# A change to a kernel

A Trainium2 kernel in raw Bass. Each change is traced through the code before it is run; then its result is given, and at the end why.

## The inputs

From the reference program:

~~~python
D_MODEL = 1024
BATCH = 1
SEQ = 256
DEPTH = 2
MEM_LEN = 256
HEAD_DIM = 64
ROPE_THETA = 10000.0
NORM_EPS = 1e-6
BLOCK = 128
SWA_HEADS = 8
SWA_KV_HEADS = 2
SWA_WINDOW = 128
MLA_HEADS = 8
MLA_Q_RANK = 384
MLA_KV_RANK = 256
MLA_NOPE_DIM = 64
MLA_ROPE_DIM = 32
MLA_V_DIM = 64
A_Q = SWA_HEADS * HEAD_DIM
A_KV = SWA_KV_HEADS * HEAD_DIM
EVEN_IN = A_Q + 2 * A_KV + MLA_Q_RANK + MLA_KV_RANK + MLA_ROPE_DIM
EVEN_SPLITS = [A_Q, A_Q + A_KV, A_Q + 2 * A_KV, A_Q + 2 * A_KV + MLA_Q_RANK,
               A_Q + 2 * A_KV + MLA_Q_RANK + MLA_KV_RANK]
EVEN_OUT = SWA_HEADS * HEAD_DIM + MLA_HEADS * MLA_V_DIM
DIL_HEADS = D_MODEL // HEAD_DIM
DIL_PATTERNS = ((128, 1), (512, 4), (2048, 16))
X_HEADS = 4
X_HEAD_DIM = 128
FFN_HIDDEN = -(-8 * D_MODEL // (3 * 256)) * 256
GRID_W = 64
CTX_LEN = 256
EPS = 1e-6
POOL_WINDOWS = (2, 4, 8, 16)
POOL_GROUPS = 4
POOL_GROUP_DIM = D_MODEL // 16
POOL_WIDTH = POOL_GROUPS * POOL_GROUP_DIM
SGU_CHUNK = 128
SGU_HEADS = 4
NA_KH = 8
def setup_inputs(seed=0):
    out = dict(first_inputs(seed))
    for name, value in second_inputs(seed + 1).items():
        if name != "x":
            out[name + "_2"] = value
    return out
def setup_inputs(seed=0):
    import zlib
    import numpy as np
    out = dict(_drawn_inputs(seed))
    spreads = {}
    factors = {'l0_mix_norm': 8.0,
     'l0_sinks': 7.463,
     'l0_q_norm': 8.0,
     'l0_kv_norm': 8.0,
     'l0_x_norm': 8.0,
     'l0_mem_norm': 8.0,
     'l0_ffn_norm': 6.231,
     'l1_mix_norm': 8.0,
     'l1_x_norm': 8.0,
     'l1_mem_norm': 8.0,
     'l1_ffn_norm': 6.571,
     'ctx_2': 21.48,
     'pool_scale_2': 2.708,
     'na_rpb_2': 7.528,
     'c_ctx_2': 8.0}
    for name, (base, spread) in spreads.items():
        noise = np.random.default_rng([zlib.crc32(name.encode()), seed]).standard_normal(out[name].shape)
        drawn = base * np.exp(spread * noise) if base else spread * noise
        out[name] = jnp.asarray(drawn.astype(out[name].dtype))
    for name, factor in factors.items():
        out[name] = (out[name] * factor).astype(out[name].dtype)
    return out
~~~

## The kernel

This version passes the check below. Parts that the changes do not touch are left out, as marked.

~~~python
from contextlib import ExitStack
import numpy as np
import concourse.bass as bass
from concourse import mybir
F32 = mybir.dt.float32
F32R = mybir.dt.float32r
I32 = mybir.dt.int32
ACT = mybir.ActivationFunctionType
ALU = mybir.AluOpType
AX = mybir.AxisListType
P = 128
D = 1024
KD = D // P
S = 256
NB = S // P
NEG = -1.0e30
EPS = 1e-6
SWA_H, MLA_H, DIL_H, X_H, NA_H = 8, 8, 16, 4, 8
FFN1 = 2816
FFN2 = 4096
BANK = 512
SLOT = 2048
NRAW = 2
# ... lines 24 to 35 stand in the diff
         ("final_g_2", 8)]
VEC_B = [("c_2", 8), ("c_ctx_2", 8), ("b_mod_2", 96), ("pool_scale_2", 4)]
def vec_columns():
    col = {}
    for base, vecs in ((0, VEC_A), (128, VEC_B)):
        at = base
        for name, rows in vecs:
            col[name] = at
            at += rows
        assert at - base <= 128
    return col
def constants():
    c = np.zeros((P, NCONST), np.float32)
    def put(name, a):
        lo, hi = CONST_COLS[name]
        c[:, lo:hi] = a
    put("ident", np.eye(P))
    put("ones", 1.0)
    rot64 = np.zeros((P, P))
    for h in range(2):
        for j in range(32):
            rot64[h * 64 + j, h * 64 + 32 + j] = -1.0
            rot64[h * 64 + 32 + j, h * 64 + j] = 1.0
    put("rot64", rot64.T)
    rot_mla = np.zeros((P, P))
    for j in range(16):
        rot_mla[64 + j, 80 + j] = -1.0
        rot_mla[80 + j, 64 + j] = 1.0
    put("rot_mla", rot_mla.T)
    rot_axial = np.zeros((P, P))
    for j in range(64):
        rot_axial[2 * j, 2 * j + 1] = -1.0
        rot_axial[2 * j + 1, 2 * j] = 1.0
    put("rot_axial", rot_axial.T)
# ... lines 70 to 72 left out
    put("window", np.tile(np.where(inside, 0.0, NEG), (2, 4)))
# ... lines 74 to 79 left out
    put("cos_axial", np.cos(ang))
    put("sin_axial", np.sin(ang))
    inv32 = (np.float32(10000.0) ** (-np.arange(0, 64, 2, dtype=np.float32) / np.float32(64))).astype(np.float32)
    put("freq64", np.tile(inv32, 4)[:, None])
# ... lines 84 to 86 left out
    put("freq_mla", f)
    spread = np.zeros((P, 4, P))
# ... lines 89 to 92 left out
def masks():
# ... lines 94 to 98 left out
    for window, dil in ((128, 1), (512, 4), (2048, 16)):
# ... lines 100 to 112 left out
def build(nc, A, out):
    vcol = vec_columns()
    ctx = ExitStack()
    with ctx:
        def sb(name, shape, dt=F32):
            return ctx.enter_context(nc.sbuf_tensor(name, shape, dt))
        def sem(name):
            return ctx.enter_context(nc.semaphore(name))
        XC = sb("resid", [P, KD, 2 * S])
        AT = sb("normed", [P, 2, KD, 2 * S], F32R)
# ... lines 123 to 126 left out
        WK = sb("work", [P, 6400])
        BIAS = sb("bias", [P, NB, NA_H, S])
        MASK = sb("mask", [P, 3 * BANK])
        CST = sb("cst", [P, NCONST])
        ROPE = sb("rope", [P, 4, S])
        SM = sb("scores", [P, 4, BANK])
        RSTD = sb("rstd", [P, 2 * S])
        PT = sb("probs_t", [P, 2, 2, BANK])
        VEC = sb("vec", [P, 256])
# ... lines 136 to 138 left out
        SINK = sb("sink", [P, 2, SWA_H])
        STAT = sb("stat", [P, 6, 8])
        EPSC = sb("eps", [P, 1])
        BN = sb("bn", [P, 4, 10])
        PSACC = [ctx.enter_context(nc.psum_tensor(f"acc{i}", [P, BANK], F32)) for i in range(4)]
# ... lines 144 to 146 left out
        SCRATCH = VEC[:, 117:128]
        SKEW = nc.dram_tensor("skew", [2, 120, 64, 127], F32, kind="Internal").ap()
        def const(name, rows=P):
            lo, hi = CONST_COLS[name]
            return CST[0:rows, lo:hi]
        ident, ones = const("ident"), const("ones")
# ... lines 153 to 162 left out
        TMP = view(PT, 2 * BANK, (2, BANK))
# ... lines 164 to 174 left out
        at_pair = Pair(AT[:, 0], AT[:, 1])
        nat = [wk(2048 * i, NB, D) for i in range(3)]
        raw_vec = wk(6144, 2, P)
        memt = view(BIAS, 2048, (KD, S))
# ... lines 179 to 193 left out
        sq1 = wk(4352, KD, S)
        sq_x = view(BIAS, 0, (KD, S))
# ... lines 196 to 217 left out
        def part(src, base, n, at=0):
# ... lines 219 to 316 left out
        for at, i in enumerate(landing):
# ... lines 318 to 321 left out
        none = bass.AP(tensor=SILC[:].tensor, offset=31, ap=[[KD * 32, P], [0, S]])
        def two_blocks(q, k, mask, v, dst, dv, h, sink=None, past=False):
            lo = 64 * (h % 2) if dv == 64 else 0
            masks = [none, none] if mask is None else [mask[:, 0:P] if past else mask[:, 0:S], mask[:, S:2 * S]]
            rows = [(0, 0, P if past else S, masks[0]), (1, S, S, masks[1])]
# ... lines 327 to 332 left out
            return dict(scores=[(q[:, 0:P], k[:, 0:P] if past else k, 0), (q[:, P:S], k, S)], rows=rows, nq=2,
                        turns=turns, sums=sums, at=(lo, dv, 0), sink=sink, first=P if past else S,
                        dst=dst if dv == P or h % 2 == 1 else None)
        causal, swa, dil = (MASK[:, BANK * i:BANK * (i + 1)] for i in range(3))
        swa_tasks = [two_blocks(halves(q_t(4, S), h, 0, S), swa_k[64 * (h % 2):64 * (h % 2) + 64, h // 4, :],
                                swa, [va[:, b, 64 * (h // 4):64 * (h // 4) + 64] for b in range(NB)],
                                ot.tiles(h // 2, h // 2 + 1), 64, h, sink=h, past=True) for h in range(SWA_H)]
# ... lines 340 to 348 left out
        def na_tasks(l):
            T = 2 * S if l == 0 else S
            q, k = q_t(4, T), k_t(4, 2 * S)
            def one_block(h, b):
                qb = halves(q, h, P * b, P * b + P)
                return dict(scores=[(qb, halves(k, h, S * i, S * i + S), S * i) for i in range(2)],
                            rows=[(0, S, S, none), (0, 0, S, BIAS[:, b, h, :])], nq=1,
# ... lines 356 to 365 left out
        def lots_before(tasks):
            return [sum(t["dst"] is not None for t in tasks[:i]) for i in range(len(tasks) + 1)]
        out_banks = {}
        def out_bank(first, lot):
            return out_banks[first][lot % len(out_banks[first])]
        def prob_slots(tasks):
# ... lines 372 to 377 stand in the diff
        w_full = [sem(f"w_full{i}") for i in range(NRAW)]
        w_high = sem("w_high_done")
        w_low = sem("w_low_done")
        w_free = sem("w_free")
        rows_copied = sem("rows_copied")
        cols_full = sem("cols_full")
        cols_free = sem("cols_free")
        acc_full = sem("acc_full")
        acc_free = [sem(f"acc_free{i}") for i in range(4)]
# ... lines 387 to 390 left out
        sq_done = sem("sq_done")
# ... lines 392 to 433 left out
        def table(t, row):
            def f(like):
                a = t(row)
                return bass.AP(tensor=a.tensor, offset=a.offset + like.start_partition() * a.ap[0][0],
                               ap=[[a.ap[0][0], like.shape[0]], [0, like.shape[1]], [1, S]])
            return f
        sin64, cos64, sin_mla, cos_mla = (table(lambda i: ROPE[:, i, :], i) for i in range(4))
        sin_axial, cos_axial = table(const, "sin_axial"), table(const, "cos_axial")
        swa_raw = [q_t(4, S)[:, 2 * i:2 * i + 2, :] for i in range(2)] + [swa_k]
# ... lines 443 to 446 left out
            per = BANK // T
            return [dst.tiles(k, min(k + per, nt)) for k in range(0, nt, per)]
        def lead_chunks(dst):
            return [dst.tiles(0, 1), dst.tiles(1, 2)] + [dst.tiles(k, k + 2) for k in range(2, KD, 2)]
        def norm_chunks(T):
# ... lines 452 to 458 stand in the diff
                  "pair": 0, "rope": 0, "spread": 0}
            mm = nc.tensor.matmul
            waited = [0]
            def go():
                fence(pe, st)
            def take(kt, n, base=0):
# ... lines 465 to 469 left out
                return view(WH, SLOT * (s % NSPLIT), (SLOT,)), view(WL, SLOT * (s % NSPLIT), (SLOT,))
# ... lines 471 to 474 left out
            def bank():
                g = st["acc"]
                st["acc"] += 1
                if g >= 4:
                    pe.wait_ge(acc_free[g % 4], g // 4)
# ... lines 480 to 484 left out
            def product(dst, triples):
                n = len(triples)
                for i, ((lh, ll), (rh, rl)) in enumerate(triples):
# ... lines 488 to 491 left out
            def arriving(groups, ready):
                kt = len(groups[0][0][1])
                for k in range(kt):
                    need(ready(k))
                    for outs in groups:
                        for j, (dst, triples) in enumerate(outs):
# ... lines 498 to 503 left out
            def groups_of(groups, ready):
                if ready is None:
# ... lines 506 to 529 left out
            def project(n, src, T=S, ready=None, m=2, kt=KD):
                for i in range(n):
                    turned(grid(take(kt, m * P), kt, m * P), [P * j for j in range(m)], src, kt, T,
                           ready=ready if i == 0 else None)
                    used()
# ... lines 535 to 571 left out
            def mean_square(sq, nt, T):
                b, w = bank(), T // 4
                for k in range(nt):
                    st["sq"] += 1
                    pe.wait_ge(sq_done, st["sq"])
                    for j in range(4):
                        ins = mm(b[32 * j:32 * j + 32, 0:w], ones[:, 0:32], sq[:, k, w * j:w * j + w],
                                 start=k == 0, stop=k == nt - 1)
                ins.then_inc(acc_full, 1)
            def spread(T, at=0):
                w, sel = T // 4, const("spread")
                st["spread"] += 1
                pe.wait_ge(root_done, st["spread"])
# ... lines 585 to 588 left out
            def copied(g):
                pe.wait_ge(acc_free[g % 4], g // 4 + 1)
# ... lines 591 to 601 left out
            def attention(tasks, mods=0, lead=None, tail=None, keys=None, ropes=None, late=None):
# ... lines 603 to 642 left out
                pe.wait_ge(rope_done, turned_by if ropes is None else ropes)
# ... lines 644 to 646 left out
                cols, rows, spare = (PSACC[(st["acc"] + i) % 4] for i in (1, 2, 3))
                out_banks[first] = [PSO, spare, rows, PSS[0]] if pairs == 2 else [PSO, spare]
                part = None
                for j in range(pairs + 2):
# ... lines 651 to 664 left out
                    if j == pairs + 1 and tail is not None:
# ... lines 666 to 670 left out
                    if 0 < j <= mods:
                        modulate((rows, rows), cols)
                all_columns()
                if part is not None:
# ... lines 675 to 701 left out
            def turn_in(src):
                for j in range(4):
                    b = bank()
                    for i in range(2):
                        for t in range(NB):
                            ins = nc.tensor.transpose(b[:, (2 * i + t) * P:(2 * i + t + 1) * P],
                                                      src[:, t, P * (2 * j + i):P * (2 * j + i + 1)], ident)
                    ins.then_inc(acc_full, 1)
            def by_head_tile(n):
                base = st["store"] - n
                return lambda k: base + k + 1
            pe.wait_ge(first_in, 16 * FIRST)
            b = bank()
            nc.tensor.transpose(b[:, 0:117], raw_vec[0:117, 0, :], ident[0:117, 0:117])
            nc.tensor.transpose(b[:, 128:244], raw_vec[0:116, 1, :], ident[0:116, 0:116]).then_inc(acc_full, 1)
# ... lines 717 to 727 stand in the diff
                    spread(S)
                ready = by_tile(S)
# ... lines 730 to 739 stand in the diff
                        c = slice(P * t, P * t + P)
                        product(b[:, c], [((AT[:, 0, k, c], AT[:, 1, k, c]), (wh[:, k, 0:P], wl[:, k, 0:P]))
                                          for k in range(KD)])
                    product(b[0:96, S:2 * S], [((wh[:, k, 64:160], wl[:, k, 64:160]),
                                                (AT[:, 0, k, 0:S], AT[:, 1, k, 0:S])) for k in range(KD)])\
                        .then_inc(acc_full, 1)
                    used()
                    project(1, at_pair)
                    project(1, at_pair, m=1)
                    project(1, at_pair)
# ... lines 750 to 755 stand in the diff
                    need(st["store"])
                    turned(grid(take(3, 576), 3, 576), [96 * h for h in range(6)], cqn, 3, S, M=96)
                    used()
                    turned(grid(take(3, 192), 3, 192), [0, 96], cqn, 3, S, M=96)
                    used()
                    heads = lambda x, k: x[:, k, :].rearrange("p (h d) -> p h d", h=8)[:, :, 64:128]
                    def mla_lead():
                        wh, wl = w = grid(take(2, 1024), 2, 1024)
                        turned(w, [P * h for h in range(8)], ckvn, 2, S)
                        rotate(mla_raw, const("rot_mla"), "mla", st["acc"] - 5)
# ... lines 766 to 772 left out
                    attention(swa_tasks + mla_tasks, MODS, lead=mla_lead, tail=heads_product, late=SWA_H // 2)
                else:
                    for i in range(9):
                        if i < 8:
                            project(1, at_pair, ready=ready if i == 0 else None)
                        else:
                            values(1)
                        if i:
                            rotate(dil_raw[i - 1:i], const("rot64"), "dil", st["acc"] - 2 - (i > 1))
                    values(2)
                    attention(dil_tasks, MODS, lead=lambda: values(1), tail=heads_product)
                pe.wait_ge(cols_free, st["pair"])
                project(3, ot)
                project(1, at_pair.tokens(S, 2 * S))
                mean_square(sq1, KD, S)
                project(1, at_pair.tokens(S, 2 * S))
                spread(S)
                values(1, blocks=(2, 3))
                project(2, at_pair, ready=by_tile(S))
                attention(x_tasks, lead=lambda: values(1, blocks=(2, 3)), keys=st["acc"] - 2)
                project(2, ot, m=4, kt=4, ready=by_head_tile(4))
                mean_square(sq1, KD, S)
                spread(S)
# ... lines 796 to 798 left out
                for kind, c in ffn_turns:
                    tiles = FFN_CHUNKS[c][1]
                    if kind == "in":
                        project(tiles, at_pair, ready=ready)
# ... lines 803 to 811 left out
            for l in range(2):
# ... lines 813 to 835 left out
                for s in range(T // S):
                    g0 = st["acc"] - T // S
                    pe.wait_ge(acc_free[g0 % 4], g0 // 4 + 1)
# ... lines 839 to 923 left out
        def _(pool):
            st = {"phase": 0, "rot": 0, "task": 0, "acc": 0}
            go = lambda: fence(pool, st)
            nc.gpsimd.memset(EPSC[:], EPS).then_inc(pad_zero, 1)
            nc.gpsimd.memset(SILC[:], 0.0).then_inc(pad_zero, 1)
            def skew():
# ... lines 930 to 932 left out
                for l in range(2):
                    pool.dma_start(lines[:, l, 48:79],
                                   A["na_rpb_2"][l].rearrange("h r c -> (h r) c")).then_inc(skew_w, 16)
                pool.wait_ge(skew_w, 32)
                for i in range(16):
                    pool.wait_ge(w_low, ffn_split[0] + 2 * i)
                    l, j = i // 8, i % 8
                    src = bass.AP(tensor=WK[:].tensor, offset=127 * l, ap=[[6400, 120], [0, 8], [1, 127]])
                    pool.dma_start(SKEW[l][:, 8 * j:8 * j + 8, :], src).then_inc(skew_w, 16)
            def rope(raw, cosv, name):
                for g, r in zip(rotated[name], raw):
                    pool.wait_ge(acc_full, g + 1)
                    nc.gpsimd.tensor_tensor(r, r, cosv(r), ALU.mult).then_inc(rot_done, 1)
                    st["rot"] += 1
                    pool.wait_ge(rot_done, st["rot"])
            def attention(tasks, lead=None):
                slots, first = prob_slots(tasks), st["task"]
                for n, t in enumerate(tasks):
                    if n == 2 and lead is not None:
                        lead()
                    pool.wait_ge(inv_done, first + n + 1)
                    p = slots[n % len(slots)][:, 0:t["first"]]
                    nc.gpsimd.tensor_scalar(p, p, STAT[:, n % len(slots), 6:7], None, ALU.mult).then_inc(p_done, 1)
                st["task"] += len(tasks)
            def bias(l):
                if l == 0:
                    pool.wait_ge(skew_w, 16 * 18)
                for r in range(4):
                    for i in range(4):
                        src = bass.AP(tensor=SKEW.tensor, offset=(l * 120 + i + 7 - r) * 64 * 127 + 63,
                                      ap=[[126, 64], [15 * 64 * 127, NA_H], [1, 64]])
                        dst = BIAS[64 * (r % 2):64 * (r % 2) + 64, r // 2, :, 64 * i:64 * i + 64]
                        pool.dma_start(dst, src).then_inc(bias_in, 16)
                pool.wait_ge(bias_in, 16 * 16 * (l + 1))
                win = const("window")
                every = bass.AP(tensor=win.tensor, offset=win.offset, ap=[list(win.ap[0]), [0, NB * NA_H], [1, S]])
                flat = view(BIAS, 0, (NB * NA_H, S))
                nc.gpsimd.tensor_tensor(flat, flat, every, ALU.add).then_inc(bias_done, 1)
            rope(swa_raw, cos64, "swa")
            attention(swa_tasks + mla_tasks, lead=lambda: rope(mla_raw, cos_mla, "mla"))
# ... lines 973 to 978 left out
            for l in range(2):
# ... lines 980 to 983 left out
                rope(na_raw(2 * S if l == 0 else S), cos_axial, f"na{l}")
                attention(na_tasks(l))
            go()
        @block.scalar
        def _(act):
            st = {"phase": 0, "chain": 0, "acc": 0, "task": 0, "sig": 0, "split": 0, "store": 0, "res": [], "lot": 0,
# ... lines 990 to 1004 stand in the diff
                st["acc"] += 1
                act.wait_ge(acc_full, g + 1)
                return PSACC[g % 4], acc_free[g % 4]
            def split(n=1):
                for _ in range(n):
                    s = st["split"]
                    if s >= len(split_ids):
                        return
                    st["split"] += 1
                    u = split_ids[s]
                    act.wait_ge(w_full[slot_of[u]], landed[u])
                    if s >= NSPLIT:
                        act.wait_ge(*split_free[s - NSPLIT])
                    nw = order[u][1]
                    nc.scalar.activation(WH[:, s % NSPLIT, 0:nw], RAW[:, slot_of[u], 0:nw], ACT.Copy)\
                        .then_inc(w_high, 1)
            def copy_out(dst, src=lambda b: b[:, 0:BANK], scale=1.0):
                b, free = bank()
                nc.scalar.activation(dst, src(b), ACT.Copy, scale=scale).then_inc(free, 1)
            def residual(n):
                st["res"] = list(range(st["acc"], st["acc"] + n))
                st["acc"] += n
            def squares(src, sq, nt, T, res=False):
                nc.scalar.activation(SCRATCH[:, st["roots"] % 11:st["roots"] % 11 + 1], EPSC[:], ACT.Sqrt)
                st["roots"] += 1
                for k in range(nt):
                    if res:
                        g = st["res"][k * len(st["res"]) // nt]
                        act.wait_ge(acc_free[g % 4], g // 4 + 1)
                    nc.scalar.activation(sq[:, k, 0:T], src[:, k, 0:T], ACT.Square).then_inc(sq_done, 1)
            def residual_squares(units, sq, T):
                nc.scalar.activation(SCRATCH[:, st["roots"] % 11:st["roots"] % 11 + 1], EPSC[:], ACT.Sqrt)
                st["roots"] += 1
                n = KD * T // BANK
                for u in range(units):
                    if u < units - 1:
                        split()
                    for i in range(n * u // units, n * (u + 1) // units):
                        g = st["acc"] + i
                        act.wait_ge(acc_free[g % 4], g // 4 + 1)
                        for k in range(KD * i // n, KD * (i + 1) // n):
                            nc.scalar.activation(sq[:, k, 0:T], XC[:, k, 0:T], ACT.Square).then_inc(sq_done, 1)
                st["acc"] += n
            def root(nt, T, at=0):
                b, free = bank()
                w = T // 4
                nc.scalar.activation(RSTD[:, at:at + w], b[:, 0:w], ACT.Sqrt, scale=1.0 / (nt * P),
                                     bias=EPSC[:]).then_inc(free, 1)
            def tmp_like(i, d):
                return view(PT, BANK * (2 + i % 2), tuple(d.shape[1:]))
            def highs(dsts, ready=None):
                for d in dsts:
                    i = st["store"]
                    st["store"] += 1
                    if ready is None:
                        st["val"] = st.get("val", 0) + 1
                        act.wait_ge(val_done, st["val"])
                    else:
                        act.wait_ge(*ready)
                    nc.scalar.activation(d.high, tmp_like(i, d.high), ACT.Copy).then_inc(high_done, 1)
# ... lines 1065 to 1081 left out
            shape2 = shape(2)
            def attention(tasks, mods=0, lead=None):
                first, pairs = st["task"], len(tasks) // 2
                rows = st["pair"]
                lots, slots = lots_before(tasks), prob_slots(tasks)
                def exps(n):
                    t = tasks[n]
                    act.wait_ge(max_done, first + n + 1)
                    stat = STAT[:, n % len(slots), :]
# ... lines 1091 to 1095 left out
                    if t["sink"] is not None:
                        ins = nc.scalar.activation(stat[:, 2:4], stat[:, 0:2], ACT.Exp,
                                                   bias=SINK[:, 0, t["sink"]:t["sink"] + 1])
# ... lines 1099 to 1106 left out
                def output(n):
                    d = tasks[n]["dst"]
                    if d is not None:
# ... lines 1110 to 1113 left out
                for j in range(pairs + 2):
                    for e in range(2):
# ... lines 1116 to 1119 left out
                        if mods and e == 0:
                            modulation_rows(rows + min(max(j - 1, 0), mods) // 2)
                    if j == 0 and lead is not None:
                        lead()
# ... lines 1124 to 1129 left out
                    p = st["pair"]
                    st["pair"] += 1
                    act.wait_ge(w_free, 2 * p + 2)
                    nc.scalar.activation(RSTD[:], pair_bank[p][:], ACT.Copy).then_inc(rows_copied, 1)
            def turned_in(dst):
                st["res"] = list(range(st["acc"], st["acc"] + 4))
# ... lines 1136 to 1154 stand in the diff
                    split()
                    highs(norm_chunks(S))
# ... lines 1157 to 1172 stand in the diff
                    split()
                    copy_out(ckv, shape2)
                    split()
                    c = vcol["c_2"]
                    nc.scalar.activation(SILC[:, :, 0:2].rearrange("p k s -> p s k"),
                                         VEC[:, c:c + 16].rearrange("p (s k) -> p s k", s=2), ACT.Silu)
                    act.wait_ge(angles, 1)
                    nc.scalar.activation(ROPE[:], ROPE[:], ACT.Sin)
                    act.drain().then_inc(chain["act"], 1)
                    act.wait_ge(chain["act"], 1)
                    squares(cq, sq_cq, 3, S)
                    squares(ckv, sq_ckv, 2, S)
# ... lines 1185 to 1187 left out
                    highs(chunks(cqn, 3, S) + chunks(ckvn, 2, S))
                    for i in range(3):
                        copy_out(mq[0:96, 2 * i:2 * i + 2, :], lambda b: shape2(b)[0:96], 96 ** -0.5)
                    split()
                    copy_out(mq[0:96, 6:8, :], lambda b: shape2(b)[0:96], 96 ** -0.5)
                    split()
                    def mla_lead():
                        for i in range(4):
                            copy_out(mk[0:64, 2 * i:2 * i + 2, :], lambda b: shape2(b)[0:64])
                        st["acc"] += 5
                        for i in range(NB):
                            copy_out(mv[:, i, :])
                        split()
                    attention(swa_tasks + mla_tasks, MODS, lead=mla_lead)
                else:
                    act.wait_ge(skew_w, 16 * 18)
                    for i, dst in enumerate(dil_raw):
                        copy_out(dst, shape2, 64 ** -0.5 if i < 4 else 1.0)
                        split()
                        st["acc"] += i > 0
                    def v_lead(i):
                        copy_out(v_dil[:, :, S * i:S * i + S], shape2)
# ... lines 1210 to 1213 left out
                    attention(dil_tasks, MODS, lead=lambda: v_lead(3))
                residual(1)
                split()
                first = st["res"]
                residual(3)
                split(3)
                st["res"] = first + st["res"]
                squares(XC, sq1, KD, S, res=True)
                copy_out(k_t(4, S)[:, 0:2, :], shape2)
# ... lines 1223 to 1241 left out
                for kind, c in ffn_turns:
                    tiles = FFN_CHUNKS[c][1]
                    if kind == "in":
                        for m in range(0, tiles, 2):
# ... lines 1246 to 1249 left out
                            nc.scalar.activation(SM[:, i % 2, :], b[:], ACT.Silu).then_inc(free, 1)
# ... lines 1251 to 1263 left out
            for l in range(2):
# ... lines 1265 to 1271 left out
                act.dma_start(raw_sgu, A["sgu_w_2"][l].rearrange("h p q -> p h q")).then_inc(sgu_in, 16)
                act.wait_ge(pad_zero, 4 + l)
                for g in range(4):
                    lo = 64 * (g % 2)
                    act.dma_start(wpool[lo:lo + 64, g // 2, lo:lo + 64], A["w_pool_2"][l, g]).then_inc(b2_in, 16)
                act.dma_start(sgu_b, A["sgu_b_2"][l:l + 1].rearrange("o h p -> o (h p)")).then_inc(b2_in, 16)
                act.dma_start(pool_a, A["pool_m"].rearrange("p (b g t) -> p b g t", b=NB, g=4)).then_inc(b2_in, 16)
# ... lines 1279 to 1287 left out
                nc.scalar.activation(BN[:, 0:nb, 8], BN[:, 0:nb, 7], ACT.Sqrt, bias=EPSC[:]).then_inc(ln_root, 1)
# ... lines 1289 to 1318 left out
                for b3 in range(3):
                    for m in range(KD):
                        b, free = bank()
                        i = st["sig"]
                        if b3 or m >= 2:
                            g = st["acc"] - 1 - 3
                            act.wait_ge(acc_free[g % 4], g // 4 + 1)
                        nc.scalar.activation(SM[:, i % 2, 0:T], b[:, 0:T], ACT.Sigmoid).then_inc(free, 1)
# ... lines 1327 to 1336 left out
                for kind, c in ffn2_turns(T):
                    if kind == "in":
                        for m in range(0, tiles, 2):
# ... lines 1340 to 1342 left out
                            for n in banks(2, T):
# ... lines 1344 to 1347 left out
                                nc.scalar.activation(SM[:, i % 2, :], b[:], ACT.Relu).then_inc(relu_done, 1)
# ... lines 1349 to 1374 left out
        def _(dve):
# ... lines 1376 to 1381 left out
            def link(ins):
                st["chain"] += 1
                ins.then_inc(chain["dve"], 1)
                dve.wait_ge(chain["dve"], st["chain"])
            def bank():
# ... lines 1387 to 1389 left out
                return PSACC[g % 4], acc_free[g % 4]
            def own(free):
                dve.wait_ge(free, (st["acc"] - 1) // 4 + 1)
            def split(n=1):
                for _ in range(n):
                    s = st["split"]
                    if s >= len(split_ids):
                        return
                    st["split"] += 1
                    u = split_ids[s]
                    dve.wait_ge(w_high, s + 1)
                    nw = order[u][1]
                    V.tensor_tensor(WL[:, s % NSPLIT, 0:nw], RAW[:, slot_of[u], 0:nw],
                                    WH[:, s % NSPLIT, 0:nw].bitcast(F32), ALU.subtract).then_inc(w_low, 1)
                    raw_free[u] = (w_low, s + 1)
            def tmp_like(i, d):
                return view(PT, BANK * (2 + i % 2), tuple(d.shape[1:]))
            def low():
# ... lines 1408 to 1410 left out
                if shifts is None:
                    ins = V.tensor_tensor(d.low, t, high, ALU.subtract)
                else:
                    for j, c, shift in shifts:
                        ins = V.scalar_tensor_tensor(d.low[:, j, c], t[:, j, c], shift, high[:, j, c], ALU.add,
# ... lines 1416 to 1428 left out
            def rstd(T, at=0):
                g = st["acc"]
                st["acc"] += 1
                dve.wait_ge(acc_free[g % 4], g // 4 + 1)
                w = T // 4
# ... lines 1434 to 1443 stand in the diff
                    i = room()
                    t = tmp_like(i, d.high)
                    for j in range(d.high.shape[1]):
                        ins = V.scalar_tensor_tensor(t[:, j, :], src[:, k, 0:T], VEC[:, gain + k:gain + k + 1],
                                                     PST[:, at:at + T], ALU.mult, ALU.mult)
                        k += 1
                    ins.then_inc(val_done, 1)
                    pending.append((i, d, None))
                flush()
            def plain_norm(src, dst, gain=None, at=0):
                rstd(S, at)
                for k in range(KD):
                    if gain is None:
                        ins = V.tensor_tensor(dst[:, k, :], src[:, k, 0:S], PST[:, at:at + S], ALU.mult)
                    else:
                        ins = V.scalar_tensor_tensor(dst[:, k, :], src[:, k, 0:S], VEC[:, gain + k:gain + k + 1],
                                                     PST[:, at:at + S], ALU.mult, ALU.mult)
                link(ins)
            def mod_gain(l, which):
                gcol = vcol[f"norm{which + 1}_g_2"] + 8 * l
                m = 48 * l + 24 * which + 8
                for s in range(2):
                    link(V.scalar_tensor_tensor(MGAIN[:, which, :, s], MODC[:, m:m + 8, s], 1.0,
                                                VEC[:, gcol:gcol + 8], ALU.add, ALU.mult))
            def mod_norm(l, which, T):
                rstd(T)
                k = 0
                for d in norm_chunks(T):
# ... lines 1472 to 1474 left out
                    for kk, j, s in parts:
                        c = slice(S * s, S * s + S)
                        ins = V.scalar_tensor_tensor(t[:, j, c], XC[:, kk, c], MGAIN[:, which, kk, s:s + 1],
                                                     PST[:, c], ALU.mult, ALU.mult)
# ... lines 1479 to 1483 left out
            def memory(l, lo=0, hi=4):
                gain = vcol[f"l{l}_mem_norm"]
                for n, d in list(enumerate(mem_chunks()))[lo:hi]:
                    i = room()
                    t = tmp_like(i, d.high)
                    for j in range(2):
                        k = 2 * n + j
                        ins = V.tensor_scalar(t[:, j, :], memn[:, k, :], VEC[:, gain + k:gain + k + 1], None, ALU.mult)
                    ins.then_inc(val_done, 1)
                    pending.append((i, d, None))
                flush()
# ... lines 1495 to 1507 left out
            def rope(raw, sinv, wide=None):
# ... lines 1509 to 1513 left out
                for i, r in enumerate(raw):
# ... lines 1515 to 1519 left out
                    V.tensor_tensor(tmp, rot, sinv(r), ALU.mult).then_inc(free, 1)
# ... lines 1521 to 1529 left out
            def residual_bank(m, gate, T):
# ... lines 1531 to 1535 left out
                else:
                    for j, k in enumerate(m):
                        for s in range(T // S):
                            c = slice(S * s, S * s + S)
                            ins = V.scalar_tensor_tensor(XC[:, k, c], b[:, T * j + S * s:T * j + S * s + S],
# ... lines 1541 to 1543 left out
            def attention(tasks, mods=0, lead=None):
# ... lines 1545 to 1552 left out
                def maxima(j):
# ... lines 1554 to 1557 left out
                    if tasks[a]["nq"] == 1:
# ... lines 1559 to 1561 left out
                        for n in (a, a + 1):
                            dve.wait_ge(chain["dve"], st["chain"] - a - 1 + n)
                            fold(n, 1, STAT[:, n % len(slots), 2:3], 0).then_inc(max_done, 1)
                    else:
                        for n in (a, a + 1):
                            h = tasks[n]["sink"]
                            low = BIG if h is None else SINK[:, 1, h:h + 1]
                            fold(n, 0, low, 0)
                            fold(n, 1, low, 1).then_inc(max_done, 1)
                def inverse(n):
                    i, t = first + n, tasks[n]
                    dve.wait_ge(exp_done, i + 1)
                    stat = STAT[:, n % len(slots), :]
                    sm = stat[:, 4:4 + t["nq"]]
                    if t["sink"] is not None:
                        link(V.tensor_tensor(sm, sm, stat[:, 2:4], ALU.add))
# ... lines 1578 to 1580 left out
                    V.tensor_scalar(p, p, stat[:, c:c + 1], None, ALU.mult).then_inc(p_done_dve, 1)
                def output(n):
                    d = tasks[n]["dst"]
                    if d is not None:
# ... lines 1585 to 1592 left out
                if lead is not None:
                    lead()
# ... lines 1595 to 1602 left out
                        split()
                    if mods:
                        modulation(done + (mods if j >= mods + 3 else min(j - 3, mods - 2)) // 2)
                    for e in range(2):
                        if j > 2:
                            output(2 * j - 6 + e)
# ... lines 1609 to 1621 stand in the diff
                link(V.tensor_scalar(ang, posf, f, None, ALU.mult))
                link(V.tensor_scalar(turns, ang, float(1 / (2 * np.pi)), quarter, ALU.mult, ALU.add))
                link(V.tensor_scalar(turns, turns, MAGIC, None, ALU.add))
                link(V.tensor_scalar(turns, turns, MAGIC, None, ALU.subtract))
                for c in (C1, C2, C3):
                    link(V.scalar_tensor_tensor(ang, turns, -c, ang, ALU.mult, ALU.add))
# ... lines 1628 to 1650 stand in the diff
                    norm(ckv, chunks(ckvn, 2, S), S, vcol["l0_kv_norm"], at=S)
                    rope(swa_raw, sin64)
                    st["acc"] += 8
                    split()
                    attention(swa_tasks + mla_tasks, MODS,
                              lead=lambda: rope(mla_raw, sin_mla, wide=mk[64:96, :, :]))
# ... lines 1657 to 1671 left out
                norm(XC, norm_chunks(S), S, vcol[f"l{l}_x_norm"], halfway=split)
# ... lines 1673 to 1680 left out
                norm(XC, norm_chunks(S), S, vcol[f"l{l}_ffn_norm"])
                split()
                for kind, c in ffn_turns:
                    tiles = FFN_CHUNKS[c][1]
                    if kind == "in":
                        for m in range(0, tiles, 2):
# ... lines 1687 to 1689 left out
                            dve.wait_ge(acc_free[g % 4], g // 4 + 1)
# ... lines 1691 to 1693 left out
                            V.tensor_tensor(TMP[:, i % 2, :], SM[:, st["sig"] % 2, :], b[:], ALU.mult).then_inc(free, 1)
# ... lines 1695 to 1706 left out
            for l in range(2):
# ... lines 1708 to 1713 left out
                dve.wait_ge(acc_free[g % 4], g // 4 + 1)
# ... lines 1715 to 1720 left out
                for b in range(nb):
                    V.tensor_scalar(vs[:, b, :], vs[:, b, :], BN[:, b, 6:7], BN[:, b, 8:9], ALU.subtract,
                                    ALU.mult).then_inc(ln_done, 1)
# ... lines 1724 to 1726 left out
                for s in range(T // S):
# ... lines 1728 to 1731 left out
                    V.tensor_scalar(t[:, 1, :], b[:, S:2 * S], VEC[:, ps + 1:ps + 2], None, ALU.mult).then_inc(free, 1)
                    pending.append((i, pot(T).tokens(S * s, S * s + S), None))
                for s in range(T // S):
# ... lines 1735 to 1737 left out
                    V.tensor_tensor(TMP[:, i % 2, :].rearrange("p (a n) -> p a n", a=2),
                                    b[:, 0:BANK].rearrange("p (a n) -> p a n", a=2),
                                    u_t(T)[:, :, c], ALU.mult).then_inc(free, 1)
# ... lines 1741 to 1752 left out
                for b3 in range(3):
                    for m in range(KD):
                        g = st["acc"]
                        st["acc"] += 1
                        dve.wait_ge(acc_free[g % 4], g // 4 + 1)
# ... lines 1758 to 1762 left out
                        V.tensor_tensor(tmp if b3 else y, SM[:, i % 2, 0:T], b[:, 0:T], ALU.mult).then_inc(free, 1)
                        if b3:
                            own(free)
                            link(V.tensor_tensor(y, y, tmp, ALU.add))
                        split()
                k = 0
                for d in norm_chunks(T):
# ... lines 1770 to 1784 left out
                for kind, c in ffn2_turns(T):
# ... lines 1786 to 1788 left out
                    if kind == "in":
                        for m in range(0, tiles, 2):
# ... lines 1791 to 1793 left out
                            for n in banks(2, T):
# ... lines 1795 to 1798 left out
                                V.tensor_tensor(TMP[:, i % 2, :], SM[:, st["sig"] % 2, :], b[:], ALU.mult)\
# ... lines 1800 to 1811 left out
                                split()
                if l == 0:
                    modulation(len(mod_units) // 2)
            plain_norm(XC, out_t, vcol["final_g_2"])
            go()
# ... lines 1817 to 1823 stand in the diff
                    kt = src.shape[1]
                    slot = RAW[:, at % NRAW, base:base + kt * n].rearrange("p (k n) -> p k n", k=kt)
                    sp.dma_start(slot[:, :, col:col + src.shape[2]], src).then_inc(w_full[at % NRAW], 16)
_DIRECT = ["x", "mem", "positions", "l0_w_in", "l0_sinks", "l0_w_uq", "l0_w_ukv", "l0_w_out", "l0_w_xq", "l0_w_xkv",
           "l0_w_xo", "l0_w_gate", "l0_w_up", "l0_w_down", "l1_w_qkv", "l1_w_out", "l1_w_xq", "l1_w_xkv", "l1_w_xo",
           "l1_w_gate", "l1_w_up", "l1_w_down", "ctx_2", "w_mod_2", "w_in_2", "w_pool_2", "sgu_w_2", "sgu_b_2",
           "na_rpb_2", "w_pool_out_2", "w_sgu_out_2", "w_attn_out_2", "w_o_2", "w_ff1_2", "w_ff2_2"]
def kernel(**inputs):
# ... lines 1832 to 1837 left out
    host["consts"], host["masks"], host["pool_m"] = constants(), masks(), pool_matrices()
# ... lines 1839 to 1846 left out
~~~

## The check

Each version is built for the chip and then run in the instruction-level simulator with its race detector on. The run must end, and the outputs must be finite and agree with the reference within bounds. A version can fail by a data race, a semaphore race, a deadlock, NaN or inf, wrong values, a read of memory that it has not written, or a refusal by the build. The simulator fills memory that was never written with NaN and refuses most reads of bytes that still belong to an earlier tile. The race detector takes semaphore waits and drains, with what follows from them, as order. Queue order serves between TensorE's matmuls and transposes, except in the row-tile case below; on another engine it does not order a compute instruction's write after an earlier compute instruction's read, whatever the distance. It also counts as data races, when nothing orders them, two engines on one PSUM bank and 32-partition quadrant, reads included; two matmuls from different row tiles of one tiling mode into one bank and quadrant; and two Pool instructions in which different Q7 cores both read or both write the same 16 partitions, the cores being counted from each operand's start partition. A wait on an engine's compute instruction covers its earlier compute instructions. Most reads of SBUF or PSUM bytes last written under another tensor's name are refused, padding included.

## Change 1, to the kernel above

~~~diff
--- before.py
+++ after.py
@@ -24,12 +24,13 @@
 NSPLIT = 2
 CONST_COLS = {}
 _at = 0
-for _name, _width in (("ident", 128), ("ones", 128), ("rot64", 128), ("rot_mla", 128), ("rot_axial", 128),
-                      ("window", 256), ("cos_axial", 256), ("sin_axial", 256), ("freq64", 1), ("freq_mla", 1),
-                      ("spread", 512)):
+for _name, _width in (("ident", 128), ("ones", 128), ("spread", 512), ("rot64", 128), ("rot_mla", 128),
+                      ("rot_axial", 128), ("window", 256), ("cos_axial", 256), ("sin_axial", 256), ("freq64", 1),
+                      ("freq_mla", 1)):
     CONST_COLS[_name] = (_at, _at + _width)
     _at += _width
 NCONST = _at
+NFIRST = CONST_COLS["rot64"][0]
 VEC_A = [("l0_mix_norm", 8), ("l0_x_norm", 8), ("l0_mem_norm", 8), ("l0_ffn_norm", 8),
          ("l1_mix_norm", 8), ("l1_x_norm", 8), ("l1_mem_norm", 8), ("l1_ffn_norm", 8),
          ("final_norm", 8), ("l0_q_norm", 3), ("l0_kv_norm", 2), ("norm1_g_2", 16), ("norm2_g_2", 16),
@@ -372,6 +373,7 @@
             wide = [MASK[:, 0:BANK], MASK[:, BANK:2 * BANK]] if tasks[0]["nq"] == 1 else []
             return [SM[:, i, :] for i in range(4)] + wide
         first_in = sem("first_in")
+        const_in = sem("const_in")
         x_in, mem_in, ctx_in = sem("x_in"), sem("mem_in"), sem("ctx_in")
         masks_in = sem("masks_in")
         angles = sem("angles")
@@ -452,7 +454,7 @@
             return lead_chunks(at_pair.tokens(0, S)) if T == S else chunks(at_pair.tokens(0, T), KD, T)
         def mem_chunks():
             return chunks(at_pair.tokens(S, 2 * S), KD, S)
-        FIRST = 4
+        FIRST = 3
         @block.tensor
         def _(pe):
             st = {"phase": 0, "acc": 0, "unit": 0, "split": 0, "task": 0, "sq": 0, "freed": 0, "store": 0,
@@ -717,11 +719,7 @@
             pe.wait_ge(x_in, 16)
             turn_in(nat[0])
             mean_square(sq_x, KD, S)
-            pe.wait_ge(mem_in, 16)
-            turn_in(nat[1])
             spread(S)
-            pe.wait_ge(ctx_in, 16)
-            turn_in(nat[2])
             for l in range(2):
                 if l:
                     mean_square(sq1, KD, S)
@@ -730,10 +728,14 @@
                 st["store"] += 4
                 if l == 0:
                     project(1, at_pair, ready=ready)
-                    mean_square(sq1, KD, S)
+                    pe.wait_ge(mem_in, 16)
+                    turn_in(nat[1])
+                    project(1, at_pair)
+                    mean_square(sq_x, KD, S)
                     project(1, at_pair)
                     spread(S, at=S)
-                    project(1, at_pair)
+                    pe.wait_ge(ctx_in, 16)
+                    turn_in(nat[2])
                     wh, wl = w = grid(take(8, 160), 8, 160)
                     b = bank()
                     for t in range(NB):
@@ -750,6 +752,7 @@
                     mean_square(sq_cq, 3, S)
                     mean_square(sq_ckv, 2, S)
                     spread(S)
+                    pe.wait_ge(const_in, 32)
                     rotate(swa_raw, const("rot64"), "swa", st["acc"] - 1)
                     spread(S, at=S)
                     st["store"] += 3
@@ -990,15 +993,11 @@
                   "pair": 0, "roots": 0}
             go = lambda: fence(act, st)
             for done, src, dst in (
-                    (first_in, bass.AP(tensor=A["positions"].tensor, offset=0, ap=[[0, P], [1, S]]),
-                     TMP[:, 0, 0:S].bitcast(I32)),
+                    (first_in, A["consts"][:, 0:NFIRST], CST[:, 0:NFIRST]),
                     (first_in, A["vec_a"], raw_vec[0:117, 0, :]), (first_in, A["vec_b"], raw_vec[0:116, 1, :]),
-                    (first_in, A["consts"], CST[:]), (x_in, A["x"][0].rearrange("(b p) d -> p b d", p=P), nat[0]),
-                    (mem_in, A["mem"][0].rearrange("(b p) d -> p b d", p=P), nat[1]),
-                    (ctx_in, A["ctx_2"][0].rearrange("(b p) d -> p b d", p=P), nat[2]),
-                    (masks_in, A["masks"], MASK[:]),
-                    (masks_in, bass.AP(tensor=A["l0_sinks"].tensor, offset=0, ap=[[0, P], [1, SWA_H]]),
-                     SINK[:, 0, :])):
+                    (const_in, bass.AP(tensor=A["positions"].tensor, offset=0, ap=[[0, P], [1, S]]),
+                     SM[:, 2, 0:S].bitcast(I32)),
+                    (const_in, A["consts"][:, NFIRST:NCONST], CST[:, NFIRST:NCONST])):
                 act.dma_start(dst, src).then_inc(done, 16)
             def bank():
                 g = st["acc"]
@@ -1136,19 +1135,15 @@
                 for j in range(4):
                     copy_out(dst[:, 2 * j:2 * j + 2, :], shape2)
             act.wait_ge(pad_zero, 2)
+            nc.scalar.activation(SCRATCH[:, 0:1], EPSC[:], ACT.Sqrt)
             b, free = bank()
             nc.scalar.activation(VEC[:, 0:117], b[:, 0:117], ACT.Copy)
             nc.scalar.activation(VEC[:, 128:244], b[:, 128:244], ACT.Copy).then_inc(free, 1)
             turned_in(XC[:, :, 0:S])
-            squares(XC, sq_x, KD, S, res=True)
             root(KD, S)
-            split(NSPLIT)
-            turned_in(memt)
-            mem_banks = st["res"]
+            split()
             highs(norm_chunks(S))
-            turned_in(XC[:, :, S:2 * S])
-            st["res"] = mem_banks
-            squares(memt, sq1, KD, S, res=True)
+            split()
             for l in range(2):
                 if l:
                     root(KD, S)
@@ -1157,16 +1152,21 @@
                     highs(mem_chunks())
                 if l == 0:
                     copy_out(swa_raw[0], shape2, 64 ** -0.5)
+                    turned_in(memt)
+                    split()
+                    squares(memt, sq_x, KD, S, res=True)
+                    copy_out(swa_raw[1], shape2, 64 ** -0.5)
                     split()
                     root(KD, S, at=S)
-                    for i, dst in enumerate(swa_raw[1:]):
-                        copy_out(dst, shape2, 1.0 if i else 64 ** -0.5)
-                        split()
-                        highs(mem_chunks()[2 * i:2 * i + 2])
+                    copy_out(swa_raw[2], shape2)
+                    split()
+                    turned_in(XC[:, :, S:2 * S])
+                    highs(mem_chunks()[0:2])
                     b, free = bank()
                     nc.scalar.activation(va, b[:, 0:S].rearrange("p (a n) -> p a n", a=2), ACT.Copy)
                     nc.scalar.activation(kr[:, 0, :], b[64:96, S:2 * S], ACT.Copy).then_inc(free, 1)
                     split()
+                    highs(mem_chunks()[2:4])
                     copy_out(cq[:, 0:2, :], shape2)
                     split()
                     copy_out(cq[:, 2, :], lambda b: b[:, 0:S])
@@ -1434,10 +1434,12 @@
                 V.reciprocal(RSTD[:, at:at + w], RSTD[:, at:at + w]).then_inc(root_done, 1)
                 st["spread"] += 1
                 dve.wait_ge(spread_done, st["spread"])
-            def norm(src, dsts, T, gain, at=0, halfway=None):
+            def norm(src, dsts, T, gain, at=0, halfway=None, lead=None):
                 rstd(T, at)
                 k = 0
                 for n, d in enumerate(dsts):
+                    if lead is not None and n == 2:
+                        lead()
                     if halfway is not None and 2 * n == len(dsts) + 1:
                         flush()
                         halfway()
@@ -1609,13 +1611,14 @@
                 if mods:
                     modulation(done + mods // 2)
                 st["task"] += len(tasks)
-            dve.wait_ge(first_in, 16 * FIRST)
             posf, turns = SM[:, 1, 0:S], SM[:, 1, S:2 * S]
-            link(V.tensor_copy(posf, TMP[:, 0, 0:S].bitcast(I32)))
             C1, C2 = 6.28125, 0.0019350051879882812
             C3 = float(2 * np.pi - C1 - C2)
             MAGIC = 12582912.0
-            for i in range(4):
+            def angle(i):
+                if i == 0:
+                    dve.wait_ge(const_in, 32)
+                    link(V.tensor_copy(posf, SM[:, 2, 0:S].bitcast(I32)))
                 f = const("freq64" if i < 2 else "freq_mla")
                 ang = ROPE[:, i, :]
                 quarter = 0.25 if i % 2 else 0.0
@@ -1628,23 +1631,36 @@
                 if i % 2:
                     link(V.tensor_scalar(ang, ang, float(np.pi / 2), None, ALU.add))
                 link(V.tensor_scalar(ang, ang, 3.1415925, -3.1415925, ALU.min, ALU.max))
-            V.tensor_copy(STAT[:, 0, 0:1], ROPE[:, 0, 0:1]).then_inc(angles, 1)
-            st["acc"] += 5
-            split(NSPLIT)
+                if i == 3:
+                    V.tensor_copy(STAT[:, 0, 0:1], ROPE[:, 0, 0:1]).then_inc(angles, 1)
+            st["acc"] += 1
+            for k in range(KD):
+                g = st["acc"] + k // 2
+                dve.wait_ge(acc_free[g % 4], g // 4 + 1)
+                V.tensor_tensor(sq_x[:, k, :], XC[:, k, 0:S], XC[:, k, 0:S], ALU.mult).then_inc(sq_done, 1)
+            st["acc"] += 4
             for l in range(2):
-                norm(XC, norm_chunks(S), S, vcol[f"l{l}_mix_norm"])
+                norm(XC, norm_chunks(S), S, vcol[f"l{l}_mix_norm"], lead=None if l else split)
                 if l:
                     split()
                     memory(1)
                 if l == 0:
-                    st["acc"] += 8 + 1
-                    split()
+                    split()
+                    angle(0)
+                    split()
+                    angle(1)
+                    split()
+                    st["acc"] += 6
                     plain_norm(memt, memn, at=S)
-                    for i in range(2):
-                        split()
-                        memory(0, 2 * i, 2 * i + 2)
-                    split(4)
-                    st["acc"] += 6
+                    split()
+                    memory(0, 0, 2)
+                    split()
+                    memory(0, 2, 4)
+                    angle(2)
+                    split()
+                    angle(3)
+                    split(2)
+                    st["acc"] += 9
                     dve.wait_ge(masks_in, 32)
                     V.tensor_scalar(SINK[:, 1, :], SINK[:, 0, :], -1.0, None, ALU.mult)
                     norm(cq, chunks(cqn, 3, S), S, vcol["l0_q_norm"])
@@ -1817,7 +1833,16 @@
             assert st["split"] == len(split_ids)
         @block.sync
         def _(sp):
+            def rows(name):
+                return A[name][0].rearrange("(b p) d -> p b d", p=P)
+            sp.dma_start(nat[0], rows("x")).then_inc(x_in, 16)
             for at, i in enumerate(landing):
+                if at == NRAW:
+                    sp.dma_start(nat[1], rows("mem")).then_inc(mem_in, 16)
+                    sp.dma_start(nat[2], rows("ctx_2")).then_inc(ctx_in, 16)
+                    sp.dma_start(MASK[:], A["masks"]).then_inc(masks_in, 16)
+                    sp.dma_start(SINK[:, 0, :], bass.AP(tensor=A["l0_sinks"].tensor, offset=0, ap=[[0, P], [1, SWA_H]]))\
+                        .then_inc(masks_in, 16)
                 if at >= NRAW:
                     sp.wait_ge(*raw_free[landing[at - NRAW]])
                 for base, n, col, src in order[i][2]:
~~~

### Trace

1. Hunks in order.
 - `CONST_COLS` is reordered. ident 0:128, ones 128:256 and spread 256:768 come first, and `NFIRST` is 768.
 - New semaphore `const_in`. `FIRST` goes from 4 to 3.
 - PE: the mem and ctx `turn_in` calls move into layer 0. The memory mean square reads `sq_x` instead of `sq1`. A `const_in` wait is added before `rotate(swa_raw…)`.
 - ACT: five DMAs are left. Positions land in `SM[:, 2, 0:S]`. There is a dummy Sqrt into `SCRATCH[:, 0:1]`, the squares of x are gone, and splits, copies and highs are reordered.
 - DVE: `norm` gains `lead`, the angles become `angle(i)`, DVE writes the x squares, and the `acc` offsets change.
 - SP: it issues x, mem, ctx, masks and sinks.

2. DMA counts. `first_in` receives consts-first, vec_a and vec_b, which is 48 = 16 * 3. `const_in` receives two DMAs, and both waiters ask for the full 32. `x_in`, `mem_in` and `ctx_in` get 16 each, `masks_in` 32. The Trainium skill's DMA page says only the full count shows landing, and no wait here asks for a partial count. At `at == NRAW` (2) the SP issues mem and ctx before `sp.wait_ge(*raw_free…)`, so they depend on no compute.

3. Are constants read before their part lands? PE's early reads are ident, ones and `const("spread")`, all below column 768 and covered by `first_in`. rot64 follows PE's own `pe.wait_ge(const_in, 32)`, and rot_mla comes later still. freq64 and freq_mla are read inside `angle(i)` after DVE's wait at i == 0. Pool's window and cos_axial reads come after `acc_full` values that PE raises past its wait.

4. Bank numbers on PE. g0 vec, g1-4 x, g5 mean square, g6 project, g7-10 mem, g11 project, g12 mean square, g13 project, g14-17 ctx, g18 the 160 block, g19, g20, g21 the three projects, g22 and g23 mean squares.
 ACT: g0; `turned_in` 1-4; root 5; `swa_raw[0]` 6; memt 7-10; `swa_raw[1]` 11; root 12; `swa_raw[2]` 13; ctx 14-17; va/kr 18; cq 19 and 20; ckv 21. These agree one by one.
 DVE: 1, then squares on g = 1+k//2, which is 1..4. `+= 4` gives 5 and rstd takes g5. `+= 6` gives 12 and `plain_norm` takes g12, waiting `acc_free[0] >= 4` (g0, 4, 8, 12). `+= 9` from 13 gives 22, the cq norm. Totals match.

5. x squares on DVE. For k = 0 the wait is `acc_free[1] >= 1`, for k = 7 `acc_free[0] >= 2`. Those are the ACT copies into XC tiles 2j, 2j+1. The last wait also covers the VEC copy that the gains need, replacing DVE's dropped `first_in` wait. DVE no longer reads anything from `first_in` directly.

6. `sq_done` is now raised by DVE (1-8) and then ACT (9-16). Could an ACT increment fill a DVE count? ACT squares memt after `root(KD, S)`, whose `bank()` waits `acc_full >= 6`. PE raises that after waiting `sq_done` 8. Hence all eight DVE increments precede, and the same path orders ACT's overwrite of `sq_x` after DVE's writes and PE's reads.

7. Would the old `sq1` have been wrong here? `sq1 = wk(4352…)` overlaps nat[2] (4096 to 6144), still unread at that time. The new code uses `sq_x`, BIAS words 0:2048; memt is 2048:4096. Disjoint.

8. Other writes while nat[1] and nat[2] are pending. `swa_raw[0]` is written before mem is turned, and `swa_raw[1]` and `swa_raw[2]` before ctx is turned. `plain_norm` writes memn beside the ctx turn. The definitions of `q_t`, `swa_k` and `memn` are left out, so the overlap cannot be decided. memn must survive until `memory(1)` in layer 1.

9. Dummy Sqrt. It reads EPSC after `pad_zero >= 2`. `squares(memt…)` with roots = 0 writes the same `SCRATCH[:, 0:1]`. Are the two ACT writes ordered? After the dummy, ACT's copies raise `acc_free`, DVE waits and raises `sq_done`, PE waits and raises `acc_full`, ACT waits in root. A wait on an engine's compute instruction covers its earlier compute instructions, so they are ordered. VEC copies end at column 117 and start again at 128, leaving the scratch alone.

10. Splits. ACT: s0, s1 around highs; s2 after memt; s3 after g11; s4 after g13; s5 after g18; s6 after g19; s7, s8 around ckv. DVE: s0 in `lead` at n == 2 of five chunks; s1; s2; s3; s4; s5; s6; then two, nine altogether, as before (2+1+2+4).
 Cycle test. DVE s2 needs ACT s2, which needs PE done with unit 0 and the memt copies; PE needs only s0 and the norm. DVE s3 needs ACT s3, which needs unit 1 used, and low s1 is done. `plain_norm` waits root g12, next in ACT after s3. Then PE needs project g13 (low s2, done) before `spread(S, at=S)`. ACT s4 needs g13 only.

11. Later part. ACT does ctx copies, then highs 0:2, g18 (unit 3, low s3 done), s5, highs 2:4. DVE does s4, `memory(0, 0, 2)`, s5, `memory(0, 2, 4)`. While DVE waits in the first memory, ACT needs only PE's ctx turn, which follows a spread that has finished. DVE s5 needs ACT s5, which needs unit 3 freed. `angle(2)`, s6 and `angle(3)` follow. ACT waits `angles` after its s8, which needs unit 6 used; unit 6 needs low s6, already done before `angle(3)`. No cycle.

12. Angle buffers. posf and turns occupy `SM[:, 1]`, positions `SM[:, 2, 0:S]`, stretched across the phase. Printed writers of SM are attention, silu, relu and sigmoid stages, all later. Each angle step uses `link`, so reuse of turns is waited for. The `angles` increment at i == 3 still precedes Sin, and the position copy has the same I32 form as before. TMP is no longer a landing place, so `highs` slots in PT meet no old reader.

13. PST. `spread(S, at=S)` writes the same bank that DVE's norm reads. PE waits `root_done` 2, raised by DVE after the norm is finished, so there is no bank conflict. Store counts on PE and DVE keep their order: five norm chunks, four memory, three of cq/ckv.

14. Weighing. No printed line gives a fault. The riskiest new access is the memory squares in `sq_x` over DVE's x squares, closed by `act.wait_ge(acc_full, g + 1)` in root's `bank()`. The leftover doubt is the unseen placement of `swa_raw` and memn against nat[1] and nat[2]. The forecast is a pass.

Verdict before the run: it passes the check (chance of passing: 82 in 100).

### Result

The version passed the check. It also gave the right result on a Trainium2 chip.

## Why change 1 passed

A near version failed with a data race:

~~~text
RaceCondition: Single-core race (core 0)
READ(bias) without proper synchronization with prior op WRITE(bias) which is Activation instruction #22, but this READ is only synchronized with Activation instructions through #21.
Prior Instruction I-15238 : ACT Activation wait:S[acc_full]>=8 out=[dt.float32@bias_set+2048:[[4096, 128], [1, 512]]] in=[dt.float32@acc3_set:[[512, 128], [1, 512]], 0, 1, 0] func=ActivationFunctionType.Copy  update:S[acc_free3]++1
Current Instruction I-15249 : ACT Activation out=[dt.float32@bias_set:[[4096, 128], [1, 256]]] in=[dt.float32@bias_set+2048:[[4096, 128], [1, 256]], 0, 1, 0] func=ActivationFunctionType.Square  update:S[sq_done]++1
~~~

From that version to this one:

~~~diff
--- before.py
+++ after.py
@@ -1155,5 +1155,5 @@
                     turned_in(memt)
                     split()
-                    squares(memt, sq_x, KD, S)
+                    squares(memt, sq_x, KD, S, res=True)
                     copy_out(swa_raw[1], shape2, 64 ** -0.5)
                     split()
~~~

The change moves the squares of `memt` close behind the four ACT copies that write `memt`, all on one engine. They hold because of `squares(memt, sq_x, KD, S, res=True)`. `turned_in` sets `st["res"]` to banks 7 to 10, and for each k `squares` runs `act.wait_ge(acc_free[g % 4], g // 4 + 1)` on the bank whose copy wrote that tile. For k = 0 that is g = 7, so `acc_free[3] >= 2`.

The near version differs only by lacking `res=True`. Its message names the pair. I-15238 is the Copy of bank 3 after `acc_full >= 8`, writing 512 words at `bias_set+2048`. I-15249 is the Square reading the first 256 of them, ordered only through Activation #21. The copy's `acc_free3` increment existed, but ACT did not wait for it.

The deciding rule is the check's own: outside TensorE, queue order alone does not order two compute instructions of one engine that conflict on the same bytes, and a semaphore wait that covers the earlier one, or an explicit drain, does. The Trainium skill's VectorE page measures stale same-engine reads on trn2 for nearby dependent operations, including a ScalarE accumulator output used as the next operation's scale. It does not measure this tile-to-tile case with instructions between, and the near version on a chip is not run.

The other new reuse, ACT writing `sq_x` over DVE's squares, is ordered by the `acc_full >= 6` wait in `root`.

The trace in hindsight. The forecast was right, but the trace never tested the read of `memt` after ACT's own copies. Steps 4 to 6 count the banks and order the writes into `sq_x`. Step 14 calls that write the riskiest access and closes it with `root`'s wait, which does not cover the copies of banks 7 to 10. The `res=True` waits do. One clause of step 5 is wrong: DVE's dropped `first_in` wait guarded the positions and the frequency constants, and `dve.wait_ge(const_in, 32)` replaces it. It never ordered ACT's VEC copy, which DVE's `acc_free` waits cover before and after the change. 

Step 8 rested on left-out lines for `q_t`, `swa_k` and `memn`. The pass shows that the checker found no conflict with `nat[1]` and `nat[2]`, and the chip run gave the right result. Step 13 took PST's bank and the target of `spread` from left-out lines too.

To carry over. When a ScalarE operation is moved behind ScalarE copies that write its input, find for each tile a wait that covers the copy's completion, or an explicit drain. A wait that protects the operation's output buffer need not protect its input.
